# Expert result gather: a DRAM result store zeroed in advance in place of out-of-range row indices and cleared gather targets

A Trainium2 kernel in raw Bass, reviewed for correctness before it was run.

## The reference

~~~python
import jax
import jax.numpy as jnp
from jax import lax
import numpy as np
D_MODEL = 1024
BATCH = 1
SEQ = 256
DEPTH = 2
GRID_W = 64
CTX_LEN = 256
HEAD_DIM = 64
N_Q_HEADS = 12
N_KV_HEADS = 4
Q_PER_KV = N_Q_HEADS // N_KV_HEADS
ATTN_WIDTH = N_Q_HEADS * HEAD_DIM
KV_WIDTH = N_KV_HEADS * HEAD_DIM
N_FOURIER_GROUPS = 4
FOURIER_GROUP_DIM = 64
FOURIER_WIDTH = N_FOURIER_GROUPS * FOURIER_GROUP_DIM
MIX_WIDTH = ATTN_WIDTH + FOURIER_WIDTH
EVEN_IN_WIDTH = ATTN_WIDTH + 2 * KV_WIDTH + FOURIER_WIDTH
EVEN_SPLITS = (ATTN_WIDTH, ATTN_WIDTH + KV_WIDTH, ATTN_WIDTH + 2 * KV_WIDTH)
CONV_WIDTH = D_MODEL
CONV_K = 3
D_FF = 2816
N_EXPERTS = 8
TOP_K = 2
D_EXPERT = 3584
Q_BLOCK = 128
ROPE_THETA = 10000.0
ROPE_AXIS_DIM = HEAD_DIM // 2
NORM_EPS = 1e-6
N_EVEN = (DEPTH + 1) // 2
N_ODD = DEPTH // 2
kernel_name = 'hybrid_fourier_gqa_shortconv_moe_dit'
def rmsnorm(x, g):
    xf = x.astype(jnp.float32)
    y = xf * lax.rsqrt(jnp.mean(xf * xf, axis=-1, keepdims=True) + NORM_EPS)
    return (y * g.astype(jnp.float32)).astype(x.dtype)
def modulate(x, g, shift, scale):
    return rmsnorm(x, g) * (1 + scale) + shift
def axial_rope_angles(n_tokens):
    rows = n_tokens // GRID_W
    row = jnp.repeat(jnp.arange(rows, dtype=jnp.float32), GRID_W)
    col = jnp.tile(jnp.arange(GRID_W, dtype=jnp.float32), rows)
    half = ROPE_AXIS_DIM // 2
    inv_freq = ROPE_THETA ** (-jnp.arange(half, dtype=jnp.float32) / half)
    return row[:, None] * inv_freq, col[:, None] * inv_freq
def rotate_axis(x, ang):
    cos = jnp.cos(ang)[None, :, None, :]
    sin = jnp.sin(ang)[None, :, None, :]
    x1, x2 = jnp.split(x, 2, axis=-1)
    return jnp.concatenate([x1 * cos - x2 * sin, x1 * sin + x2 * cos], axis=-1)
def rope_2d(x, ang_row, ang_col):
    xf = x.astype(jnp.float32)
    out = jnp.concatenate([rotate_axis(xf[..., :ROPE_AXIS_DIM], ang_row),
                           rotate_axis(xf[..., ROPE_AXIS_DIM:], ang_col)], axis=-1)
    return out.astype(x.dtype)
def heads(t, n):
    return t.reshape(t.shape[0], t.shape[1], n, HEAD_DIM)
def gqa_attend(q, k, v):
    b, lq = q.shape[0], q.shape[1]
    n_blk = lq // Q_BLOCK
    kf = k.astype(jnp.float32)
    qb = q.reshape(b, n_blk, Q_BLOCK, N_KV_HEADS, Q_PER_KV, HEAD_DIM).transpose(1, 0, 2, 3, 4, 5)
    scale = HEAD_DIM ** -0.5
    def one_block(q_blk):
        s = jnp.einsum('bqkgd,bskd->bkgqs', q_blk.astype(jnp.float32), kf) * scale
        p = jax.nn.softmax(s, axis=-1).astype(v.dtype)
        return jnp.einsum('bkgqs,bskd->bqkgd', p, v)
    o = lax.map(one_block, qb)
    return o.transpose(1, 0, 2, 3, 4, 5).reshape(b, lq, ATTN_WIDTH)
def fourier_mix(u):
    b, l = u.shape[0], u.shape[1]
    ug = u.reshape(b, l, N_FOURIER_GROUPS, FOURIER_GROUP_DIM).astype(jnp.float32)
    z = jnp.fft.fft2(ug, axes=(1, 3), norm='ortho')
    return jnp.real(z).reshape(b, l, FOURIER_WIDTH).astype(u.dtype)
def parallel_fourier_gqa(h_lat, h_ctx, w_in, q_gain, k_gain, w_out, ang_row, ang_col, ctx_out):
    q, k, v, f = jnp.split(h_lat @ w_in, EVEN_SPLITS, axis=-1)
    q = rope_2d(rmsnorm(heads(q, N_Q_HEADS), q_gain), ang_row, ang_col)
    k = rope_2d(rmsnorm(heads(k, N_KV_HEADS), k_gain), ang_row, ang_col)
    v = heads(v, N_KV_HEADS)
    if ctx_out:
        q_c, k_c, v_c, f_c = jnp.split(h_ctx @ w_in, EVEN_SPLITS, axis=-1)
        q_c = rmsnorm(heads(q_c, N_Q_HEADS), q_gain)
    else:
        k_c, v_c = jnp.split(h_ctx @ w_in[:, ATTN_WIDTH:ATTN_WIDTH + 2 * KV_WIDTH], 2, axis=-1)
    k_c = rmsnorm(heads(k_c, N_KV_HEADS), k_gain)
    v_c = heads(v_c, N_KV_HEADS)
    attn = gqa_attend(q, jnp.concatenate([k, k_c], axis=1), jnp.concatenate([v, v_c], axis=1))
    y_lat = jnp.concatenate([attn, fourier_mix(f)], axis=-1) @ w_out
    y_ctx = None
    if ctx_out:
        attn_c = gqa_attend(q_c, k_c, v_c)
        y_ctx = jnp.concatenate([attn_c, fourier_mix(f_c)], axis=-1) @ w_out
    return y_lat, y_ctx
def short_conv3(u, w):
    up = jnp.pad(u, ((0, 0), (1, 1), (0, 0)))
    return up[:, :-2] * w[0] + up[:, 1:-1] * w[1] + up[:, 2:] * w[2]
def gated_short_conv(h, w_in, conv_w, w_out):
    b_gate, c_gate, u = jnp.split(h @ w_in, 3, axis=-1)
    return (b_gate * short_conv3(c_gate * u, conv_w)) @ w_out
def swiglu(h, w_gate, w_up, w_down):
    return (jax.nn.silu(h @ w_gate) * (h @ w_up)) @ w_down
def moe_swiglu(h, router, w_gate, w_up, w_down):
    logits = (h @ router).astype(jnp.float32)
    probs = jax.nn.softmax(logits, axis=-1)
    vals, idx = lax.top_k(probs, TOP_K)
    wts = vals / jnp.sum(vals, axis=-1, keepdims=True)
    combine = jnp.sum(jax.nn.one_hot(idx, N_EXPERTS, dtype=jnp.float32) * wts[..., None], axis=-2)
    combine = combine.astype(h.dtype)
    out = jnp.zeros_like(h)
    for e in range(N_EXPERTS):
        out = out + combine[..., e:e + 1] * swiglu(h, w_gate[e], w_up[e], w_down[e])
    return out
def _normal(key, shape, fan_in):
    return jax.random.normal(key, shape, jnp.float32) * (fan_in ** -0.5)
def setup_inputs(seed: int = 0) -> dict:
    key = jax.random.key(seed)
    ks = jax.random.split(key, 21)
    D = D_MODEL
    f32 = jnp.float32
    return {
        'x': jax.random.normal(ks[0], (BATCH, SEQ, D), f32),
        'c': jax.random.normal(ks[1], (BATCH, D), f32),
        'ctx': jax.random.normal(ks[2], (BATCH, CTX_LEN, D), f32),
        'c_ctx': jax.random.normal(ks[3], (D,), f32),
        'ada_w': _normal(ks[4], (DEPTH, D, 6 * D), D),
        'ada_b': 0.02 * jax.random.normal(ks[5], (DEPTH, 6 * D), f32),
        'norm_w': 1.0 + 0.05 * jax.random.normal(ks[6], (DEPTH, 4, D), f32),
        'e_w_in': _normal(ks[7], (N_EVEN, D, EVEN_IN_WIDTH), D),
        'e_q_gain': 1.0 + 0.05 * jax.random.normal(ks[8], (N_EVEN, HEAD_DIM), f32),
        'e_k_gain': 1.0 + 0.05 * jax.random.normal(ks[9], (N_EVEN, HEAD_DIM), f32),
        'e_w_out': _normal(ks[10], (N_EVEN, MIX_WIDTH, D), MIX_WIDTH),
        'e_ffn_gate': _normal(ks[11], (N_EVEN, D, D_FF), D),
        'e_ffn_up': _normal(ks[12], (N_EVEN, D, D_FF), D),
        'e_ffn_down': _normal(ks[13], (N_EVEN, D_FF, D), D_FF),
        'o_w_in': _normal(ks[14], (N_ODD, D, 3 * CONV_WIDTH), D),
        'o_conv_w': _normal(ks[15], (N_ODD, CONV_K, CONV_WIDTH), CONV_K),
        'o_w_out': _normal(ks[16], (N_ODD, CONV_WIDTH, D), CONV_WIDTH),
        'o_router': _normal(ks[17], (N_ODD, D, N_EXPERTS), D),
        'o_exp_gate': _normal(ks[18], (N_ODD, N_EXPERTS, D, D_EXPERT), D),
        'o_exp_up': _normal(ks[19], (N_ODD, N_EXPERTS, D, D_EXPERT), D),
        'o_exp_down': _normal(ks[20], (N_ODD, N_EXPERTS, D_EXPERT, D), D_EXPERT),
    }
def reference(x, c, ctx, c_ctx, ada_w, ada_b, norm_w, e_w_in, e_q_gain, e_k_gain, e_w_out,
              e_ffn_gate, e_ffn_up, e_ffn_down, o_w_in, o_conv_w, o_w_out, o_router,
              o_exp_gate, o_exp_up, o_exp_down):
    ang_row, ang_col = axial_rope_angles(x.shape[1])
    s_c = jax.nn.silu(c)
    s_ctx = jax.nn.silu(c_ctx)
    for i in range(DEPTH):
        even = (i % 2 == 0)
        ctx_out = any(j % 2 == 0 for j in range(i + 1, DEPTH))
        ctx_in = even or ctx_out
        g_pre_mix, g_post_mix, g_pre_ch, g_post_ch = norm_w[i, 0], norm_w[i, 1], norm_w[i, 2], norm_w[i, 3]
        sh1, sc1, gt1, sh2, sc2, gt2 = jnp.split((s_c @ ada_w[i] + ada_b[i])[:, None, :], 6, axis=-1)
        h_lat = modulate(x, g_pre_mix, sh1, sc1)
        h_ctx = None
        if ctx_in:
            csh1, csc1, cgt1, csh2, csc2, cgt2 = jnp.split(s_ctx @ ada_w[i] + ada_b[i], 6, axis=-1)
            h_ctx = modulate(ctx, g_pre_mix, csh1, csc1)
        if even:
            e = i // 2
            y_lat, y_ctx = parallel_fourier_gqa(h_lat, h_ctx, e_w_in[e], e_q_gain[e], e_k_gain[e],
                                                e_w_out[e], ang_row, ang_col, ctx_out)
        else:
            o = i // 2
            y_lat = gated_short_conv(h_lat, o_w_in[o], o_conv_w[o], o_w_out[o])
            y_ctx = gated_short_conv(h_ctx, o_w_in[o], o_conv_w[o], o_w_out[o]) if ctx_out else None
        x = x + gt1 * rmsnorm(y_lat, g_post_mix)
        if ctx_out:
            ctx = ctx + cgt1 * rmsnorm(y_ctx, g_post_mix)
        h_lat = modulate(x, g_pre_ch, sh2, sc2)
        if even:
            y_lat = swiglu(h_lat, e_ffn_gate[e], e_ffn_up[e], e_ffn_down[e])
        else:
            y_lat = moe_swiglu(h_lat, o_router[o], o_exp_gate[o], o_exp_up[o], o_exp_down[o])
        x = x + gt2 * rmsnorm(y_lat, g_post_ch)
        if ctx_out:
            h_ctx = modulate(ctx, g_pre_ch, csh2, csc2)
            if even:
                y_ctx = swiglu(h_ctx, e_ffn_gate[e], e_ffn_up[e], e_ffn_down[e])
            else:
                y_ctx = moe_swiglu(h_ctx, o_router[o], o_exp_gate[o], o_exp_up[o], o_exp_down[o])
            ctx = ctx + cgt2 * rmsnorm(y_ctx, g_post_ch)
    return x
_drawn_inputs = setup_inputs
def setup_inputs(seed=0):
    import zlib
    import numpy as np
    out = dict(_drawn_inputs(seed))
    spreads = {}
    factors = {'e_q_gain': 3.7, 'e_k_gain': 2.891}
    for name, (base, spread) in spreads.items():
        noise = np.random.default_rng([zlib.crc32(name.encode()), seed]).standard_normal(out[name].shape)
        drawn = base * np.exp(spread * noise) if base else spread * noise
        out[name] = jnp.asarray(drawn.astype(out[name].dtype))
    for name, factor in factors.items():
        out[name] = (out[name] * factor).astype(out[name].dtype)
    return out
~~~

## The kernel before

This version passed the check below.

Parts that the change does not touch are left out, as marked.

~~~python
from contextlib import ExitStack
import numpy as np
import concourse.bass as bass
from concourse import mybir
P = 128
D = 1024
KD = D // P
SEQ = 256
TB = SEQ // P
CTX = 256
NKB = (SEQ + CTX) // P
HD = 64
NQ, NKV = 12, 4
PAIRS = NQ // 2
AW, KW, FW = NQ * HD, NKV * HD, 256
FG = 64
GRID_W = 64
D_FF = 2816
NF = D_FF // P
E = 8
DE = 3584
NFE = DE // P
EPS = 1e-6
SCALE = HD ** -0.5
RING = 7
UNIT = 4096
BANK = 512
PART = 256
WIDTHS = (64, 96, 128, 144, 160, 192, 256)
WIDE = 2
TURN_AFTER = 3
BLOCKS = {64: [(0, 64)], 96: [(0, 64), (64, 32)], 128: [(0, 128)], 144: [(0, 128), (128, 32)],
          160: [(0, 128), (128, 32)],
          192: [(0, 128), (128, 64)], 256: [(0, 128), (128, 128)]}
HEAD_ORDER = [h for g in range(2) for i in range(3) for h in (6 * g + i, 6 * g + 3 + i)]
F32 = mybir.dt.float32
I32 = mybir.dt.int32
ALU = mybir.AluOpType
ACT = mybir.ActivationFunctionType
AX = mybir.AxisListType.X
ADA1_FROM = 3
def stream_order():
# ... lines 43 to 45 left out
    order += ada0[:6] + [("wout", j) for j in range(2)] + ada0[6:]
    for u in range(NF // 2):
        order.append(("gu", u))
        if u >= ADA1_FROM:
            order += ada1[u - ADA1_FROM:u - ADA1_FROM + 1] if u < ADA1_FROM + 6 else []
    order += [("down", j) for j in range(-(-NF // 4))]
    for j in range(6):
        order += [("owin", j), ada1[6 + j]]
    order += [("owout", j) for j in range(2)]
    return order
ORDER = stream_order()
AT = {what: n for n, what in enumerate(ORDER)}
BASE = len(ORDER)
GU_UNITS = NFE // 2
PER_EXPERT = GU_UNITS + NFE // 4
UNITS = BASE + E * PER_EXPERT
assert len(WIDTHS) <= 8
HALF = UNIT // 2
HALVES = 2 * PER_EXPERT
HOME = [p % (2 * RING) for p in range(HALVES)]
HOMES = max(HOME) + 1
STAYS = [HOME.count(h) for h in range(HOMES)]
STAY = [HOME[:p].count(HOME[p]) for p in range(HALVES)]
LAST_HOME = HOME[HALVES - 1]
RETURNED = 96
# ... lines 71 to 76 left out
C_ID, C_ONE, C_REV, C_PICK, C_ROWS, C_POW, C_EXP, C_TOK, C_END = 0, 128, 256, 264, 266, 270, 278, 286, 288
EMPTY = 65536.0
LAYOUTS = [(0, 64), (0, 128), (64, 32), (128, 32), (128, 64), (128, 128)]
def build(nc, stream, x_in, ctx_in, vecs, consts, rope, dft, gains, ada_b, norm_w, late, out):
    ctx = ExitStack()
    with ctx:
        def sb(name, shape, dt=F32):
            return ctx.enter_context(nc.sbuf_tensor(name, shape, dt))
        def sem(name):
            return ctx.enter_context(nc.semaphore(name))
        ring = sb("ring", [P, RING, UNIT])
        x = sb("x", [P, TB, D])
        hT = sb("hT", [P, KD, SEQ])
        xn = sb("xn", [P, TB, D])
        aT = sb("aT", [P, NFE * SEQ])
        hTe = sb("hTe", [P, KD, SEQ])
        wide_acc = sb("acc", [P, 8 * D])
        acc = wide_acc[:, 0:6 * D]
        gg = wide_acc[:, 6 * D:8 * D].rearrange("p (i d) -> p i d", i=2)
        vec = sb("vec", [P, V_END])
        cst = sb("cst", [P, C_END])
        silu_c = sb("silu_c", [P, KD, 2])
        ab = sb("ab", [P, 5, 2, KD])
        mods0 = sb("mods0", [P, 2, KD, 2])
        stat = sb("stat", [P, 128])
        eps = sb("eps", [P, 1])
        widths_at = sb("widths_at", [1, 1], I32)
        row_of = sb("row_of", [P, TB * 2])
        row_at = sb("row_at", [P, TB * 2], I32)
        token_at = sb("token_at", [P, 2, E], I32)
        rows_store = nc.dram_tensor("rows_store", (SEQ, D), F32).ap()
        row_y = sb("row_y", [P, TB * 2], I32)
        y_store = nc.dram_tensor("y_store", (SEQ * E, D), F32).ap()
        slot_table = nc.dram_tensor("slot_table", (SEQ * E, 2), F32).ap()
        ps = ctx.enter_context(nc.psum_tensor("ps", [P, 8, BANK], F32))
        ident, ones, rev = cst[:, C_ID:C_ID + P], cst[:, C_ONE:C_ONE + P], cst[:, C_REV:C_REV + E]
        pick, pick_rows = cst[:, C_PICK:C_PICK + 2], cst[:, C_ROWS:C_ROWS + 4]
        pow8 = cst[0:1, C_POW:C_POW + E]
        expert_ids, token_ids = cst[:, C_EXP:C_EXP + E], cst[:, C_TOK:C_TOK + TB]
        ctx_x = hTe[:, :, :].rearrange("p k t -> p (k t)").rearrange("p (b d) -> p b d", b=TB)
        hTc = acc[:, 4096:6144].rearrange("p (k t) -> p k t", k=KD)
        kT = acc[:, 4096:5120].rearrange("p (j t) -> p j t", j=NKV // 2)
        mod_part = xn[:, :, :].rearrange("p b (h n) -> p (b h) n", h=2)
        qT = hTe[:, 0:PAIRS, :]
        mixT = hT
        q_tok = aT[:, 0:1536].rearrange("p (b n) -> p b n", b=TB)
        k_tok = aT[:, 1536:2560].rearrange("p (b n) -> p b n", b=NKB)
        probs = xn[:, :, :].rearrange("p b (h n) -> p (b h) n", h=2)
        probsT = aT[:, 0:2048].rearrange("p (r n) -> p r n", r=4)
        v_tok = aT[:, 2560:3584].rearrange("p (b n) -> p b n", b=NKB)
        f_tok = aT[:, 3584:4096].rearrange("p (b n) -> p b n", b=TB)
        dftL = aT[:, 4096:5120].rearrange("p (b n) -> p b n", b=TB)
        dftD = aT[:, 5120:5376].rearrange("p (b n) -> p b n", b=2)
        roped = aT[:, 5376:5888]
        rope_t = aT[:, 5888:6400].rearrange("p (w c b n) -> p w c b n", w=2, c=2, b=TB)
        gain_t = aT[:, 6400:6656].rearrange("p (w c n) -> p w c n", w=2, c=2)
        rotated = aT[:, 6656:7168]
        fA = [roped, rotated]
        red_rows = rotated
        gated = hTe[:, 0:4, :]
        gated_e = hT[:, 0:4, :].rearrange("p (r k) t -> p r k t", r=2)
        aT_e = aT[:, :].rearrange("p (u b n) -> p u b n", b=2, n=256)
        conv_in = hTe[:, :, :].rearrange("p k t -> p (k t)")[:, 0:2 * (SEQ + 2)].rearrange("p (r n) -> p r n", r=2)
        conv_c = hTe[:, 4:6, :]
        conv_s = hTe[:, 6:8, :]
        y_sum = xn
        y_more = hTe[:, :, :].rearrange("p k t -> p (k t)").rearrange("p (b d) -> p b d", b=TB)
        y_slot = acc[:, 2048:4096].rearrange("p (b d) -> p b d", b=2)
        empties = aT[:, 5632:5664]
        slot_list = acc[:, 4096:4192].rearrange("p (c w) -> p c w", w=2)
        entry = acc[:, 4192:4200].rearrange("p (b j w) -> p b j w", b=TB, w=2)
        ramp = acc[:, 4304:4561]
        selT = acc[:, 4608:5120].rearrange("p (b t) -> p b t", b=2)
        sel = acc[:, 5120:5632].rearrange("p (b s) -> p b s", b=TB)
        before, beats = acc[:, 5632:5760], acc[:, 5760:5888]
        iota, iota1 = ramp[:, 0:SEQ], ramp[:, 1:SEQ + 1]
        duel = acc[:, 2048:2304].rearrange("p (b e h f) -> p b e h f", b=TB, e=E, h=2)
        router_s = acc[:, 5888:5952].rearrange("p (k e) -> p k e", e=E)
        shift_r = acc[:, 5952:6016].rearrange("p (e k) -> p e k", e=E)
        shift_sum, shift_logit = acc[:, 6016:6024], acc[:, 6024:6032]
        junk = hTe[:, :, :].rearrange("p k t -> p (k t)").rearrange("p (b d) -> p b d", b=TB)
        def small(a, n, w):
            return acc[:, 4200 + a:4200 + a + 2 * n].rearrange("p (b e) -> p b e", b=TB)[:, :, 0:w]
        logit, rank, first, second, chosen = (small(16 * i, 8, 8) for i in range(5))
        slot_of = small(80, 8, 8)
        landed = [[sem(f"landed{s}_{h}") for h in range(2)] for s in range(RING)]
        used = [sem(f"used{s}") for s in range(RING)]
        landed_more = [sem(f"landed_more{h}") for h in range(HOMES - 2 * RING)]
        given_back = [sem(f"given_back{h}") for h in range(HOMES)]
        small_in, x_in_s, ctx_in_s, tables_in = sem("small_in"), sem("x_in"), sem("ctx_in"), sem("tables_in")
        rows_in, bias_in, late_in = sem("rows_in"), sem("bias_in"), sem("late_in")
        acc_zero, tables_ok, psum_zero, eps_ok = sem("acc_zero"), sem("tables_ok"), sem("psum_zero"), sem("eps_ok")
        silu_ok, mod_sums, mod_ok = sem("silu_ok"), sem("mod_sums"), sem("mod_ok")
        dchain, achain, pchain = sem("dve_chain"), sem("act_chain"), sem("pool_chain")
        root, xn_ok, xT_ok, x_ok = sem("root"), sem("xn_ok"), sem("xT_ok"), sem("x_ok")
        hT_act, hT_dve, raw_act, raw_dve = sem("hT_act"), sem("hT_dve"), sem("raw_act"), sem("raw_dve")
        proj, square, ssum, qk_root = sem("proj"), sem("square"), sem("ssum"), sem("qk_root")
        head_ok, v_ok = sem("head_ok"), sem("v_ok")
        kT_ps, kT_ok, fA_ps, fA_ok, qT_ps, qT_ok, f_ps, f_ok = (
            sem(n) for n in ("kT_ps", "kT_ok", "fA_ps", "fA_ok", "qT_ps", "qT_ok", "f_ps", "f_ok"))
        score, negmax, prob, probT_ps, probT_ok, pv, o_ok = (
            sem(n) for n in ("score", "negmax", "prob", "probT_ps", "probT_ok", "pv", "o_ok"))
        y_ps, norm_p, mod_rows, mod_part_ok = (
            sem(n) for n in ("y_ps", "norm_p", "mod_rows", "mod_part_ok"))
        red_ps, red_ok, rows_ok, ada_acc = sem("red_ps"), sem("red_ok"), sem("rows_ok"), sem("ada_acc")
        gu_ps, silu_out, a_ok = sem("gu_ps"), sem("silu_out"), sem("a_ok")
        c_out, z_ok, conv_ps = sem("c_out"), sem("z_ok"), sem("conv_ps")
        logit_ps, exp_in, exp_out, chosen_ok, rank_ps, width_ok = (
            sem(n) for n in ("logit_ps", "exp_in", "exp_out", "chosen_ok", "rank_ps", "width_ok"))
        sel_ok, gather_ps, hTe_act, hTe_dve = (
            sem(n) for n in ("sel_ok", "gather_ps", "hTe_act", "hTe_dve"))
        e_ps, e_silu, e_a, eT_ps, eT_ok, selT_ok, ye_ps, ye_act, ye_dve, comb_ps, comb_ok = (
            sem(n) for n in ("e_ps", "e_silu", "e_a", "eT_ps", "eT_ok", "selT_ok", "ye_ps", "ye_act", "ye_dve",
                             "comb_ps", "comb_ok"))
        table_empty, entries_ok, table_s, rows_out_s, lists_in, token_at_ok, rows_back = (
            sem(n) for n in ("table_empty", "entries_ok", "table_s", "rows_out", "lists_in", "token_at_ok", "rows_back"))
        stored = sem("stored")
        router_ok, shift_ps, rows_free, hTe_wide, y_sq = (
            sem(n) for n in ("router_ok", "shift_ps", "rows_free", "hTe_wide", "y_sq"))
        returned, row_y_ok, y_back, y_more_back, y_both, rows_zero = (
            sem(n) for n in ("returned", "row_y_ok", "y_back", "y_more_back", "y_both", "rows_zero"))
        def slot(what):
            return ring[:, AT[what] % RING, :]
        def wait_landed(eng, what):
            n = AT[what]
            for h in range(2):
                eng.wait_ge(landed[n % RING][h], 16 * (n // RING + 1))
        def used_up(ins, what):
            ins.then_inc(used[AT[what] % RING], 1)
        def home_at(home):
            if home >= 2 * RING:
                at = (0, 5 * D)[home - 2 * RING]
                return wide_acc[:, at:at + HALF]
            return ring[:, ring_slot(home), home % 2 * HALF:(home % 2 + 1) * HALF]
        def home_landed(home):
            return landed_more[home - 2 * RING] if home >= 2 * RING else landed[ring_slot(home)][home % 2]
# ... lines 213 to 223 left out
        HEADS = [4, 4, 4, 4, 8, 8, 4, 4]
        hstat = sb("hstat", [P, 3, 40])
        att = sb("att", [P, 3, TB * NQ])
        rt = sb("rt", [P, 8, TB])
        def hcols(i, blk):
            c = sum(HEADS[:blk])
# ... lines 230 to 284 left out
        def _(pool):
            pool.memset(acc[:, 0:4096], 0.0).then_inc(pchain, 1)
            wait_landed(pool, ("mod", 2))
            pool.dma_start(rope_t.rearrange("p w c b n -> p (w c b n)"), rope).then_inc(tables_in, 16)
            pool.dma_start(gain_t.rearrange("p w c n -> p (w c n)"), gains.to_broadcast([P, 256])).then_inc(tables_in, 16)
            pool.wait_ge(pchain, 1)
            pool.dma_start(acc[0:1, 0:4096], ada_b[0:1, 2048:6144]).then_inc(bias_in, 16)
            wait_landed(pool, ("mod", 3))
            pool.dma_start(dftL, dft[:, 0:1024].rearrange("p (b n) -> p b n", b=TB)).then_inc(tables_in, 16)
            pool.dma_start(dftD, dft[:, 1024:1280].rearrange("p (b n) -> p b n", b=2)).then_inc(tables_in, 16)
            for i in range(2):
                pool.dma_start(gg[:, i, :], norm_w[2 * i + 1:2 * i + 2, :].to_broadcast([P, D])).then_inc(rows_in, 16)
            pool.wait_ge(red_ps, 6)
            pool.wait_ge(score, TB * NQ)
            pool.wait_ge(f_ps, 1)
            pool.memset(acc[:, :], 0.0).then_inc(pchain, 1)
            pool.wait_ge(pchain, 2)
            pool.dma_start(acc[0:1, :], ada_b[1:2, :]).then_inc(bias_in, 16)
            pool.wait_ge(head_ok, 8)
            pool.memset(empties, EMPTY).then_inc(pchain, 1)
            pool.wait_ge(pchain, 3)
            pool.dma_start(slot_table.rearrange("(p r) w -> p (r w)", p=P), empties).then_inc(table_empty, 16)
            pool.wait_ge(x_ok, 4 * TB)
            for i in range(2):
                pool.dma_start(gg[:, i, :], norm_w[4 + 2 * i + 1:4 + 2 * i + 2, :].to_broadcast([P, D])).then_inc(rows_in, 16)
            pool.wait_ge(red_ps, 13)
            pool.dma_start(ramp, late[:, 0:257]).then_inc(late_in, 16)
            pool.dma_start(acc[:, 5632:5888], late[:, 257:513]).then_inc(late_in, 16)
            pool.wait_ge(xn_ok, 5 * TB)
            pool.dma_start(rows_store.rearrange("(b p) d -> p b d", p=P), xn[:, :, :]).then_inc(rows_out_s, 16)
            pool.wait_ge(table_empty, 16)
            pool.wait_ge(entries_ok, 1)
            for b in range(TB):
                for j in range(2):
                    pool.indirect_dma_start(
                        out=slot_table, in_=entry[:, b, j, :], in_offset=None,
                        out_offset=bass.IndirectOffsetOnAxis(ap=row_at[:, 2 * b + j:2 * b + j + 1], axis=0),
                    ).then_inc(table_s, 16)
            pool.wait_ge(table_s, 16 * 2 * TB)
# ... lines 324 to 331 left out
            pool.wait_ge(lists_in, 32)
            for b, o in enumerate((1, 5)):
                last = pool.tensor_copy(token_at[:, b, :], slot_list[:, o * E:(o + 1) * E, 0])
            last.then_inc(token_at_ok, 1)
            pool.wait_ge(token_at_ok, 1)
            pool.wait_ge(rows_out_s, 16)
            def fetch_rows(e):
                if e == 1:
                    pool.wait_ge(rows_free, 1)
                pool.wait_ge(gather_ps, 4 * e)
                for b in range(TB):
                    pool.indirect_dma_start(
                        out=xn[:, b, :], out_offset=None, in_=rows_store,
                        in_offset=bass.IndirectOffsetOnAxis(ap=token_at[:, b, e:e + 1], axis=0),
                        bounds_check=SEQ - 1, oob_is_err=False).then_inc(rows_back, 16)
            fetch_rows(1)
            for o in (0, 2, 3, 4):
                load_list(o)
            for e in range(2, E):
                fetch_rows(e)
            def fetch_results(dst, j, back):
                for b in range(TB):
                    pool.indirect_dma_start(
                        out=dst[:, b, :], out_offset=None, in_=y_store,
                        in_offset=bass.IndirectOffsetOnAxis(ap=row_y[:, 2 * b + j:2 * b + j + 1], axis=0),
                        bounds_check=SEQ * E - 1, oob_is_err=False).then_inc(back, 16)
            pool.wait_ge(gather_ps, 4 * E)
            pool.memset(y_sum[:, :, :], 0.0).then_inc(rows_zero, 1)
            pool.wait_ge(rows_zero, 1)
            pool.wait_ge(row_y_ok, 1)
            pool.wait_ge(returned, RETURNED * E)
            fetch_results(y_sum, 0, y_back)
            pool.wait_ge(e_ps, E * GU_UNITS)
            pool.memset(y_more, 0.0).then_inc(rows_zero, 1)
            pool.wait_ge(rows_zero, 2)
            fetch_results(y_more, 1, y_more_back)
        @block.scalar
        def _(act):
            links = [0]
            def link(ins):
                links[0] += 1
                ins.then_inc(achain, 1)
                act.wait_ge(achain, links[0])
            def rms(src, junk, st, n):
                link(act.activation(junk, src, ACT.Square, accum_out=st[0]))
                act.activation(st[1], st[0], ACT.Sqrt, bias=eps[:, 0:1], scale=1.0 / n).then_inc(root, 1)
            act.wait_ge(small_in, 32)
            act.activation(silu_c[:, :, :], vec[:, V_C:V_C + 2 * KD].rearrange("p (k v) -> p k v", v=2),
                           ACT.Silu).then_inc(silu_ok, 1)
            act.wait_ge(eps_ok, 1)
# ... lines 382 to 486 left out
            post_pre(0, 2)
            for j in range(NF):
                act.wait_ge(gu_ps, j + 1)
                act.activation(gated[:, j % 4, :], ps[:, j % 4, 0:SEQ], ACT.Silu).then_inc(silu_out, 1)
            post_pre(1, 3)
# ... lines 492 to 507 left out
                for k in range(KD // 2):
                    if k % 2 == 0:
                        act.wait_ge(gather_ps, count + k // 2 + 1)
                    act.activation(hTe[:, k, :], ps[:, k // 2, (k % 2) * SEQ:(k % 2 + 1) * SEQ], ACT.Identity,
                                   bias=ab[:, 4, 1, k:k + 1], scale=ab[:, 4, 0, k:k + 1]).then_inc(hTe_act, 1)
            for k in range(KD // 2):
                if k % 2 == 0:
                    act.wait_ge(gather_ps, k // 2 + 1)
                act.activation(hTe[:, k, 0:P], ps[:, k // 2, (k % 2) * SEQ:(k % 2) * SEQ + P], ACT.Identity,
                               bias=ab[:, 4, 1, k:k + 1], scale=ab[:, 4, 0, k:k + 1]).then_inc(hTe_act, 1)
            act.wait_ge(width_ok, 1)
            widths = act.alloc_register("act_widths")
            which = act.alloc_register("act_which")
            act.reg_load(widths, widths_at[0:1, 0:1])
            by_slot = y_store.rearrange("(s e) d -> s e d", e=E)
            act.sem_inc(ye_act, 2)
            act.sem_inc(returned, RETURNED)
            with act.Fori(0, E) as e:
                act.reg_alu(which, widths, 7, ALU.bitwise_and)
                act.reg_alu(widths, widths, 3, ALU.logical_shift_right)
                def take_turned(u):
                    act.wait_ge(eT_ps, e * GU_UNITS + u + 1)
                    act.activation(aT_e[:, u, :, :].rearrange("p b n -> p (b n)"), ps[:, 6 + u % 2, :],
                                   ACT.Copy).then_inc(eT_ok, 1)
                def silu_units(wide):
                    for u in range(GU_UNITS):
                        act.wait_ge(e_ps, e * GU_UNITS + u + 1)
                        q = 2 * (u % 2)
                        act.activation(gated_e[:, u % 2, :, :], ps[:, q:q + 2, 0:SEQ], ACT.Silu).then_inc(e_silu, 1)
                        if u and not wide:
                            take_turned(u - 1)
# ... lines 539 to 542 left out
                with act.If_lt(which, WIDE):
                    silu_units(False)
                with act.Else():
                    with act.If(e < 1):
# ... lines 547 to 553 left out
                with act.If(e < E - 1):
                    take_gather(e * 4 + 4)
                act.wait_ge(returned, e * RETURNED + RETURNED)
                for b in (1, 0):
                    act.wait_ge(ye_ps, e * 4 + 4 - 2 * b)
                    act.activation(y_slot[:, b, 0:BANK], ps[:, 4 + 2 * b, :], ACT.Copy).then_inc(ye_act, 1)
                def store_blocks(blocks):
                    act.wait_ge(ye_act, e * 2 + 4)
                    act.wait_ge(ye_dve, e * 2 + 4)
                    count = 0
                    for b, (s0, n) in enumerate(blocks):
                        cols = D // (P // n)
                        for r in range(P // n):
                            act.dma_start(by_slot[s0:s0 + n, e, r * cols:(r + 1) * cols],
                                          y_slot[n * r:n * (r + 1), b, 0:cols]).then_inc(returned, 16)
                            count += 16
                    if count < RETURNED:
                        act.sem_inc(returned, RETURNED - count)
                def store_from(i):
                    blocks = BLOCKS[WIDTHS[i]]
# ... lines 574 to 584 left out
            for b in range(TB):
                act.wait_ge(comb_ok, 2 * b + 2)
                rms(y_sum[:, b, :], y_more[:, b, :], post_stat(3, b), D)
            for b in range(TB):
                act.wait_ge(x_ok, 6 * TB + b + 1)
# ... lines 590 to 592 left out
        def _(dve):
# ... lines 594 to 610 left out
            def shift_scale(h):
# ... lines 612 to 614 left out
                link(dve.tensor_tensor(mods0[:, :, ks, :], ps[:, 6, 0:32].rearrange("p (s k v) -> p s k v", s=2, v=2)[:, :, ks, :],
                                       b0.unsqueeze(3).to_broadcast([P, 2, KD // 2, 2]), ALU.add))
                for v in range(2):
                    dve.tensor_copy(ab[:, v, 1, ks], mods0[:, 0, ks, v])
# ... lines 619 to 655 left out
            def head_block(blk):
# ... lines 657 to 667 left out
                link(dve.tensor_tensor(heads, ps[:, blk, 0:nh * HD].rearrange("p (h d) -> p h d", d=HD),
                                       hcols(2, blk).unsqueeze(2).to_broadcast([P, nh, HD]), ALU.mult))
                if 2 <= blk < NKB:
                    dve.tensor_tensor(heads, heads, gain_t[:, 1, 0:1, :].to_broadcast([P, nh, HD]),
                                      ALU.mult).then_inc(head_ok, 1)
                    return
                b = blk % 2
                dve.tensor_tensor(roped[:, 0:nh * HD].rearrange("p (h d) -> p h d", d=HD), heads,
                                  rope_t[:, w, 0, b:b + 1, :].to_broadcast([P, nh, HD]), ALU.mult)
                for a in range(2):
                    part = dst.rearrange("p (h x a d) -> p h x a d", x=2, a=2, d=16)[:, :, :, 1 - a, :]
                    to = rotated[:, 0:nh * HD].rearrange("p (h x a d) -> p h x a d", x=2, a=2, d=16)[:, :, :, a, :]
                    tab = rope_t[:, w, 1, b, :].rearrange("p (x a d) -> p x a d", x=2, a=2)[:, :, a, :]
                    last = dve.tensor_tensor(to, part, tab.unsqueeze(1).to_broadcast([P, nh, 2, 16]), ALU.mult)
                link(last)
                dve.tensor_tensor(dst, roped[:, 0:nh * HD], rotated[:, 0:nh * HD], ALU.add).then_inc(head_ok, 1)
# ... lines 684 to 768 left out
            units1 = [(s, h) for s in range(6) for h in range(2)]
            for j in range(NF):
                dve.wait_ge(silu_out, j + 1)
                dve.tensor_tensor(aT[:, j * SEQ:(j + 1) * SEQ], gated[:, j % 4, :], ps[:, j % 4, SEQ:2 * SEQ],
                                  ALU.mult).then_inc(a_ok, 1)
                if j == 3:
# ... lines 775 to 785 left out
            for j in range(KD):
# ... lines 787 to 791 left out
                for t in (1, 2):
                    c = V_CONV + KD * t + j
                    link(dve.scalar_tensor_tensor(out=conv_s[:, r, :], in0=conv_in[:, r, t:t + SEQ],
                                                  scalar=vec[:, c:c + 1], in1=conv_s[:, r, :], op0=ALU.mult,
                                                  op1=ALU.add))
                dve.tensor_tensor(aT[:, j * SEQ:(j + 1) * SEQ], conv_s[:, r, :], ps[:, 2 * r, 0:SEQ],
                                  ALU.mult).then_inc(z_ok, 1)
                if 1 <= j < 7:
# ... lines 800 to 809 left out
            router = vec[:, V_ROUTER:V_ROUTER + KD * E].rearrange("p (k e) -> p k e", e=E)
            dve.tensor_tensor(router_s, router, ab[:, 4, 0, :].unsqueeze(2).to_broadcast([P, KD, E]), ALU.mult)
            link(dve.tensor_tensor(shift_r, router.rearrange("p k e -> p e k"),
                                   ab[:, 4, 1, :].unsqueeze(1).to_broadcast([P, E, KD]), ALU.mult))
            dve.tensor_reduce(shift_sum, shift_r, AX, ALU.add).then_inc(router_ok, 1)
            for b in range(TB):
# ... lines 816 to 823 left out
            for b in range(TB):
                dve.wait_ge(logit_ps, b + 1)
                last = dve.scalar_tensor_tensor(out=logit[:, b, :], in0=ps[:, 3 * b, 0:E],
                                                scalar=pre_stat(4, b)[2], in1=shift_logit, op0=ALU.mult, op1=ALU.add)
            link(last)
            dve.wait_ge(late_in, 32)
            others = logit.unsqueeze(2).to_broadcast([P, TB, E, E])
            selves = logit.unsqueeze(3).to_broadcast([P, TB, E, E])
            dve.tensor_tensor(duel[:, :, :, 0, :], others, selves, ALU.is_ge)
            link(dve.tensor_tensor(duel[:, :, :, 1, :], others, selves, ALU.is_gt))
            both = duel.rearrange("p b e h f -> p b (e h f)")
            link(dve.tensor_tensor(both, both, beats.unsqueeze(1).to_broadcast([P, TB, 2 * E * E]), ALU.mult))
            link(dve.tensor_reduce(rank, duel.rearrange("p b e h f -> p b e (h f)"), AX, ALU.add))
            dve.tensor_scalar(chosen, rank, 2.0, None, ALU.is_lt).then_inc(chosen_ok, 1)
            dve.tensor_scalar(first, rank, 0.0, None, ALU.is_equal)
            link(dve.tensor_scalar(second, rank, 1.0, None, ALU.is_equal))
            link(dve.tensor_tensor(rank, second, logit, ALU.mult))
            dve.tensor_reduce(rt[:, 1, :], rank, AX, ALU.add)
            link(dve.tensor_reduce(rt[:, 0, :], logit, AX, ALU.max))
            dve.tensor_tensor(rt[:, 3, :], rt[:, 1, :], rt[:, 0, :], ALU.subtract).then_inc(exp_in, 1)
            dve.wait_ge(rank_ps, 1)
# ... lines 845 to 853 left out
            wsum = hstat[0:1, 0, 0:E]
            link(dve.tensor_scalar(wsum, count, float(WIDTHS[0]), None, ALU.is_gt))
            for w in WIDTHS[1:-1]:
                link(dve.scalar_tensor_tensor(out=wsum, in0=count, scalar=float(w), in1=wsum, op0=ALU.is_gt, op1=ALU.add))
            link(dve.tensor_tensor(wsum, wsum, pow8, ALU.mult))
            link(dve.tensor_reduce(hstat[0:1, 1, 0:1], wsum, AX, ALU.add))
# ... lines 860 to 873 left out
            link(dve.tensor_scalar(rt[:, 5, :], rt[:, 4, :], 1.0, None, ALU.add))
            link(dve.reciprocal(rt[:, 6, :], rt[:, 5, :]))
            link(dve.tensor_tensor(rt[:, 7, :], rt[:, 4, :], rt[:, 6, :], ALU.mult))
            for j in range(2):
                dve.tensor_copy(entry[:, :, j, 0], token_ids)
                dve.tensor_copy(entry[:, :, j, 1], rt[:, 6 + j, :])
            link(dve.scalar_tensor_tensor(out=logit, in0=slot_of, scalar=float(E),
                                          in1=expert_ids.unsqueeze(1).to_broadcast([P, TB, E]),
                                          op0=ALU.mult, op1=ALU.add))
            link(dve.tensor_tensor(first, first, logit, ALU.mult))
            link(dve.tensor_tensor(second, second, logit, ALU.mult))
            at = row_of.rearrange("p (b j) -> p b j", j=2)
            link(dve.tensor_reduce(at[:, :, 0], first, AX, ALU.add))
            link(dve.tensor_reduce(at[:, :, 1], second, AX, ALU.add))
            dve.tensor_copy(row_at[:, :], row_of[:, :]).then_inc(entries_ok, 1)
            away = logit[:, :, 0:2]
            for j, choice in enumerate((first, second)):
                last = dve.tensor_scalar(away[:, :, j], choice[:, :, E - 1], 0.0, EMPTY, ALU.is_gt, ALU.mult)
            link(last)
            link(dve.tensor_tensor(at, at, away, ALU.add))
            dve.tensor_copy(row_y[:, :], row_of[:, :]).then_inc(row_y_ok, 1)
            dve.sem_inc(ye_dve, 2)
            widths, which, wide, list0, list1 = (
                dve.alloc_register(f"dve_{n}") for n in ("widths", "which", "wide", "list0", "list1"))
            dve.wait_ge(width_ok, 1)
            dve.reg_load(widths, widths_at[0:1, 0:1])
            def next_width():
                dve.reg_alu(widths, widths, 3, ALU.logical_shift_right)
            def weigh():
                dve.reg_alu(which, widths, 7, ALU.bitwise_and)
                dve.reg_alu(wide, which, WIDE, ALU.is_ge)
                dve.reg_alu(list0, wide, E, ALU.mult)
                dve.reg_alu(wide, which, WIDTHS.index(160), ALU.is_ge)
                dve.reg_alu(list1, which, wide, ALU.subtract)
                dve.reg_alu(wide, which, WIDE, ALU.is_lt)
                dve.reg_alu(list1, list1, wide, ALU.add)
                dve.reg_alu(list1, list1, E, ALU.mult)
                dve.reg_alu(list0, list0, E - 1, ALU.add)
                dve.reg_alu(list1, list1, E - 1, ALU.add)
                dve.wait_ge(lists_in, 16 * sum(P // n for _, n in LAYOUTS))
                for b, r in enumerate((list0, list1)):
                    at = bass.ds(dve.snap(r, min_val=0, max_val=len(LAYOUTS) * E - 1), 1)
                    last = dve.tensor_scalar(selT[:, b, :], iota, slot_list[:, at, 0], slot_list[:, at, 1],
                                             ALU.is_equal, ALU.mult)
                last.then_inc(selT_ok, 1)
            with dve.Fori(0, E) as e:
# ... lines 920 to 927 left out
                with dve.Else():
                    weigh()
                    dve.wait_ge(y_back, 16 * TB)
                    for b in range(TB):
                        last = dve.tensor_scalar(y_sum[:, b, :], y_sum[:, b, :], rt[:, 6, b:b + 1], None, ALU.mult)
                    link(last)
                    dve.wait_ge(y_more_back, 16 * TB)
                    for b in range(TB):
                        last = dve.scalar_tensor_tensor(out=y_sum[:, b, :], in0=y_more[:, b, :],
                                                        scalar=rt[:, 7, b:b + 1], in1=y_sum[:, b, :],
                                                        op0=ALU.mult, op1=ALU.add)
                    last.then_inc(y_both, 1)
                dve.wait_ge(returned, e * RETURNED + RETURNED)
                for b in (1, 0):
                    dve.wait_ge(ye_ps, e * 4 + 3 - 2 * b)
                    dve.tensor_copy(y_slot[:, b, BANK:2 * BANK], ps[:, 5 + 2 * b, :]).then_inc(ye_dve, 1)
            dve.wait_ge(y_both, 1)
            for i in range(4):
                dve.wait_ge(comb_ps, i + 1)
                part = y_sum[:, i // 2, (i % 2) * BANK:(i % 2 + 1) * BANK]
                dve.tensor_tensor(part, part, ps[:, 4 + i, :], ALU.add).then_inc(comb_ok, 1)
            for b in range(TB):
# ... lines 950 to 952 left out
                link(dve.reciprocal(st[2], st[1]))
                link(dve.scalar_tensor_tensor(out=y_more[:, b, :], in0=y_sum[:, b, :], scalar=st[2],
                                              in1=gg[:, 1, :], op0=ALU.mult, op1=ALU.mult))
                dve.tensor_tensor(x[:, b, :], x[:, b, :], y_more[:, b, :], ALU.add).then_inc(x_ok, 1)
        @block.tensor
        def _(pe):
# ... lines 959 to 1199 left out
            for j in range(4):
                gu_products(j, P, SEQ, ("gu", 0) if j == 2 else None).then_inc(gu_ps, 1)
            for j in range(4, NF):
                if j % 2 == 0:
                    wait_landed(pe, ("gu", j // 2))
                pe.wait_ge(a_ok, j - 3)
                gu_products(j, 0, SEQ, None if j % 2 else ("gu", j // 2 - 1)).then_inc(gu_ps, 1)
                if j == 5:
                    pe.wait_ge(ada_acc, 8)
# ... lines 1209 to 1214 left out
            def columns_ffn():
                pe.wait_ge(rows_ok, 2)
                pe.wait_ge(a_ok, NF)
                columns(0)
            project([("down", j) for j in range(-(-NF // 4))], 4, NF, lambda k: aT[:, k * SEQ:(k + 1) * SEQ], 3,
# ... lines 1220 to 1286 left out
            pe.matmul(ps[0:1, 4, 0:E], ones[:, 0:1], chosen[:, 0, :], start=True, stop=False)
            pe.matmul(ps[0:1, 4, 0:E], ones[:, 0:1], chosen[:, 1, :], start=False, stop=True).then_inc(rank_ps, 1)
            def gather(slots):
                for j in range(4):
# ... lines 1291 to 1505 left out
def kernel(**inputs):
# ... lines 1507 to 1559 left out
    consts = np.concatenate([np.eye(P), np.ones((P, P)), np.tile(E - np.arange(E), (P, 1)),
                             np.arange(P)[:, None] % 32 == np.arange(2),
                             np.arange(P)[:, None] == 32 * np.arange(4),
                             np.tile(8.0 ** np.arange(E), (P, 1)), np.tile(np.arange(E) - E, (P, 1)),
                             np.arange(P)[:, None] + P * np.arange(TB)], axis=1).astype(f32)
    above = np.stack([np.tril(np.ones((E, E)), -1), np.triu(np.ones((E, E)), 1)], axis=1).reshape(1, -1)
    late = np.concatenate([np.tile(np.arange(SEQ + 1), (P, 1)), np.triu(np.ones((P, P)), 1),
                           np.tile(above, (P, 1))], axis=1).astype(f32)
# ... lines 1568 to 1588 left out
    args = [nc.dram_tensor(k, v.shape, F32, kind="ExternalInput").ap() for k, v in arrays.items()]
    out = nc.dram_tensor("out", (SEQ, D), F32, kind="ExternalOutput").ap()
# ... lines 1591 to 1594 left out
~~~

## The change

Each token adds up the results of its two experts by gathering rows from `y_store`. The last expert's rows are added by a matmul instead. The earlier version pushed those rows out of range through a second index table, `row_y`, and cleared the gather targets first. This version fills `y_store` with zeros early, from a zeroed piece of `aT`, so that the gather can use `row_at` directly and the last expert's rows contribute nothing. That removes an index table, several Vector instructions and two Pool memsets from the end of the kernel.

~~~diff
--- before.py
+++ after.py
@@ -104,9 +104,8 @@
         row_of = sb("row_of", [P, TB * 2])
         row_at = sb("row_at", [P, TB * 2], I32)
         token_at = sb("token_at", [P, 2, E], I32)
         rows_store = nc.dram_tensor("rows_store", (SEQ, D), F32).ap()
-        row_y = sb("row_y", [P, TB * 2], I32)
         y_store = nc.dram_tensor("y_store", (SEQ * E, D), F32).ap()
         slot_table = nc.dram_tensor("slot_table", (SEQ * E, 2), F32).ap()
         ps = ctx.enter_context(nc.psum_tensor("ps", [P, 8, BANK], F32))
         ident, ones, rev = cst[:, C_ID:C_ID + P], cst[:, C_ONE:C_ONE + P], cst[:, C_REV:C_REV + E]
@@ -141,9 +140,9 @@
         conv_s = hTe[:, 6:8, :]
         y_sum = xn
         y_more = hTe[:, :, :].rearrange("p k t -> p (k t)").rearrange("p (b d) -> p b d", b=TB)
         y_slot = acc[:, 2048:4096].rearrange("p (b d) -> p b d", b=2)
-        empties = aT[:, 5632:5664]
+        zeros, empties = aT[:, 5120:6144], aT[:, 6144:6176]
         slot_list = acc[:, 4096:4192].rearrange("p (c w) -> p c w", w=2)
         entry = acc[:, 4192:4200].rearrange("p (b j w) -> p b j w", b=TB, w=2)
         ramp = acc[:, 4304:4561]
         selT = acc[:, 4608:5120].rearrange("p (b t) -> p b t", b=2)
@@ -192,10 +191,10 @@
             sem(n) for n in ("table_empty", "entries_ok", "table_s", "rows_out", "lists_in", "token_at_ok", "rows_back"))
         stored = sem("stored")
         router_ok, shift_ps, rows_free, hTe_wide, y_sq = (
             sem(n) for n in ("router_ok", "shift_ps", "rows_free", "hTe_wide", "y_sq"))
-        returned, row_y_ok, y_back, y_more_back, y_both, rows_zero = (
-            sem(n) for n in ("returned", "row_y_ok", "y_back", "y_more_back", "y_both", "rows_zero"))
+        returned, y_zero, y_back, y_more_back, y_both = (
+            sem(n) for n in ("returned", "y_zero", "y_back", "y_more_back", "y_both"))
         def slot(what):
             return ring[:, AT[what] % RING, :]
         def wait_landed(eng, what):
             n = AT[what]
@@ -300,11 +299,15 @@
             pool.memset(acc[:, :], 0.0).then_inc(pchain, 1)
             pool.wait_ge(pchain, 2)
             pool.dma_start(acc[0:1, :], ada_b[1:2, :]).then_inc(bias_in, 16)
             pool.wait_ge(head_ok, 8)
+            pool.memset(zeros, 0.0).then_inc(pchain, 1)
             pool.memset(empties, EMPTY).then_inc(pchain, 1)
-            pool.wait_ge(pchain, 3)
+            pool.wait_ge(pchain, 4)
             pool.dma_start(slot_table.rearrange("(p r) w -> p (r w)", p=P), empties).then_inc(table_empty, 16)
+            pool.wait_ge(gu_ps, NF)
+            pool.dma_start(y_store.rearrange("(p r) d -> p r d", p=P),
+                           zeros.unsqueeze(1).to_broadcast([P, SEQ * E // P, D])).then_inc(y_zero, 16)
             pool.wait_ge(x_ok, 4 * TB)
             for i in range(2):
                 pool.dma_start(gg[:, i, :], norm_w[4 + 2 * i + 1:4 + 2 * i + 2, :].to_broadcast([P, D])).then_inc(rows_in, 16)
             pool.wait_ge(red_ps, 13)
@@ -352,19 +355,14 @@
             def fetch_results(dst, j, back):
                 for b in range(TB):
                     pool.indirect_dma_start(
                         out=dst[:, b, :], out_offset=None, in_=y_store,
-                        in_offset=bass.IndirectOffsetOnAxis(ap=row_y[:, 2 * b + j:2 * b + j + 1], axis=0),
-                        bounds_check=SEQ * E - 1, oob_is_err=False).then_inc(back, 16)
+                        in_offset=bass.IndirectOffsetOnAxis(ap=row_at[:, 2 * b + j:2 * b + j + 1], axis=0),
+                    ).then_inc(back, 16)
             pool.wait_ge(gather_ps, 4 * E)
-            pool.memset(y_sum[:, :, :], 0.0).then_inc(rows_zero, 1)
-            pool.wait_ge(rows_zero, 1)
-            pool.wait_ge(row_y_ok, 1)
             pool.wait_ge(returned, RETURNED * E)
             fetch_results(y_sum, 0, y_back)
             pool.wait_ge(e_ps, E * GU_UNITS)
-            pool.memset(y_more, 0.0).then_inc(rows_zero, 1)
-            pool.wait_ge(rows_zero, 2)
             fetch_results(y_more, 1, y_more_back)
         @block.scalar
         def _(act):
             links = [0]
@@ -519,8 +517,9 @@
             widths = act.alloc_register("act_widths")
             which = act.alloc_register("act_which")
             act.reg_load(widths, widths_at[0:1, 0:1])
             by_slot = y_store.rearrange("(s e) d -> s e d", e=E)
+            act.wait_ge(y_zero, 16)
             act.sem_inc(ye_act, 2)
             act.sem_inc(returned, RETURNED)
             with act.Fori(0, E) as e:
                 act.reg_alu(which, widths, 7, ALU.bitwise_and)
@@ -885,15 +884,10 @@
             at = row_of.rearrange("p (b j) -> p b j", j=2)
             link(dve.tensor_reduce(at[:, :, 0], first, AX, ALU.add))
             link(dve.tensor_reduce(at[:, :, 1], second, AX, ALU.add))
             dve.tensor_copy(row_at[:, :], row_of[:, :]).then_inc(entries_ok, 1)
-            away = logit[:, :, 0:2]
-            for j, choice in enumerate((first, second)):
-                last = dve.tensor_scalar(away[:, :, j], choice[:, :, E - 1], 0.0, EMPTY, ALU.is_gt, ALU.mult)
-            link(last)
-            link(dve.tensor_tensor(at, at, away, ALU.add))
-            dve.tensor_copy(row_y[:, :], row_of[:, :]).then_inc(row_y_ok, 1)
             dve.sem_inc(ye_dve, 2)
+            dve.wait_ge(y_zero, 16)
             widths, which, wide, list0, list1 = (
                 dve.alloc_register(f"dve_{n}") for n in ("widths", "which", "wide", "list0", "list1"))
             dve.wait_ge(width_ok, 1)
             dve.reg_load(widths, widths_at[0:1, 0:1])
~~~

## The check

The check is the build for the chip, then a run in the instruction-level simulator with its race detector on. The run must end, and the outputs must be finite and agree with the reference within bounds. The ways it can end:

A. it passes
B. a data race: two accesses to the same memory (SBUF, PSUM or DRAM) that nothing orders, a PSUM bank conflict among them
C. a semaphore race: a wait that different increments can meet, or an increment or clear that is not ordered with a wait and can change what the wait sees
D. deadlock or hang: instructions wait on each other for ever, whether the build finds the cycle, the simulator stops, or the run times out
E. NaN or inf turns up in an output or on the way
F. wrong values: finite, but they differ from the reference by more than the check allows
G. a read of memory that was never written or still holds another tile's data, or an access out of bounds
H. the build refuses the kernel: no space, an operand or instruction that the hardware rules do not allow, or a check of the builder such as low-precision accumulation
I. the chip stops the program with an error

## The review, before the run

**Where `zeros` lives.** The new buffer is `zeros, empties = aT[:, 5120:6144], aT[:, 6144:6176]`. Its other users, in time order, are:

- `dftD` (5120:5376), `roped` (5376:5888) and the first part of `rope_t` (5888:6400), all from the attention phase. Pool waits for `score` 24, `f_ps` 1 and `head_ok` 8 before the memset. `head_ok` 8 closes `rope_t`. `dftD` and the Fourier use of `roped` rest on `f_ps` 1 being the last Fourier product, which the hidden lines must confirm.
- The layer 0 FFN. Vector writes `aT[:, j * SEQ:(j + 1) * SEQ]` for `j in range(NF)`. NF is 2816/128 = 22, so the writes cover columns 0 to 5632. Step j=20 writes 5120:5376 and j=21 writes 5376:5632. **Both lie inside `zeros`.** The old `empties` began at 5632, exactly past the FFN.
- The layer 1 convolution writes only 0:2048.
- The experts' `aT_e` covers all 7168 columns. `dve.wait_ge(y_zero, 16)` and `act.wait_ge(y_zero, 16)` stand before the expert loops, so this use is closed.

**What orders the FFN with `zeros`.** There are two unordered pairs with Vector's FFN writes.

1. Pool `memset(zeros, 0.0)` against Vector's j=20 and j=21 writes. The memset increments `pchain`, and in the visible code only Pool waits on `pchain`. The `bias_in` DMA was issued before the memset. The next signals that Pool gives are `table_empty`, which Pool itself waits for, and `y_zero`, which Vector waits for only before the expert loop. No path leads from the memset to the FFN writes.
2. The `y_store` fill reads `zeros` after `pool.wait_ge(gu_ps, NF)`. `gu_ps` 22 says that PE finished the products of j=21. The Vector multiply of j=21 comes after that, behind `silu_out` 22. PE waits only for `a_ok` j-3 = 18 before j=21, so j=20 may also be pending. The fill moves 2048 × 4 KiB = 8 MiB, so it is still reading `zeros` when Vector writes 5120:5632. Nothing makes Vector wait for `y_zero` there.

Even with lucky timing, half of each source row would hold FFN activations. The last expert's rows of `y_store` would then be nonzero in columns 0:512, and the gather would add them to the output. A wait on `a_ok` would not mend this, because the zeros are already overwritten. The buffer must lie at or above column 5632, and 1024 columns do fit there. That holds with the memset before the FFN and the fill after it, as here.

**Checked and found sound.**

- The fill DMA has a 128-partition source with a zero step over 16 rows, and the destination names each element once. The Trainium skill, "DMA: Bandwidth & Descriptors", allows a repeated source. Shapes match: 2048/128 = 16 rows of D.
- `pchain` counts: acc, acc, zeros, empties make 4, and the wait is for 4.
- Fill against expert stores: Activation waits for `y_zero` 16 before any store. Pool's gather follows `returned` 768, which comes after Activation's initial increment. The total of 96 + 7·96 fits a last expert that does not store.
- Removed clears: `row_at` is always in range, so both gathers write every row of `y_sum` and `y_more`. `gather_ps` 32 and `e_ps` 112 still guard the reuse of `xn` and `hTe`.
- `row_at` is ready, since Pool already waited for `entries_ok`. `row_y_ok` and `rows_zero` have no visible user left.
- Deadlock: `gu_ps` 22 needs nothing that Pool issues after that wait. Layer 1's `rows_in` loads come later.

The least trustworthy place is `zeros` at 5120:6144 against FFN blocks 20 and 21. The race detector should report either the memset or the fill DMA against Vector's write before any output is compared.

A 3%, B 89%, C 1%, D 1%, E 1%, F 4%, G 0.5%, H 0.5%, I 0%.

Forecast: B

## The result

The version failed with a data race.

~~~text
RaceCondition: Single-core race (core 0)
WRITE(aT) without proper synchronization with prior op WRITE(aT) which is Pool instruction #15, but this WRITE is only synchronized with Pool instructions through #13.
Prior Instruction I-606 :  PL Memset wait:S[head_ok]>=8 out=[dt.float32@aT_set+5120:[[7168, 128], [1, 1024]]] mode=Const constant=0  update:S[pool_chain]++1
Current Instruction I-2096 : DVE TensorTensor wait:S[silu_out]>=21 out=[dt.float32@aT_set+5120:[[7168, 128], [1, 256]]] in=[dt.float32@hTe_set:[[2048, 128], [1, 256]], dt.float32@ps_set+256:[[4096, 128], [1, 256]]] op=AluOpType.mult  update:S[a_ok]++1
~~~

## The repair

A later version passed the same check. Against the failing version:

~~~diff
--- before.py
+++ after.py
@@ -135,19 +135,19 @@
         gated = hTe[:, 0:4, :]
         gated_e = hT[:, 0:4, :].rearrange("p (r k) t -> p r k t", r=2)
         aT_e = aT[:, :].rearrange("p (u b n) -> p u b n", b=2, n=256)
         conv_in = hTe[:, :, :].rearrange("p k t -> p (k t)")[:, 0:2 * (SEQ + 2)].rearrange("p (r n) -> p r n", r=2)
         conv_c = hTe[:, 4:6, :]
         conv_s = hTe[:, 6:8, :]
         y_sum = xn
         y_more = hTe[:, :, :].rearrange("p k t -> p (k t)").rearrange("p (b d) -> p b d", b=TB)
         y_slot = acc[:, 2048:4096].rearrange("p (b d) -> p b d", b=2)
-        zeros, empties = aT[:, 5120:6144], aT[:, 6144:6176]
+        zeros, empties = aT[:, 5632:6656], aT[:, 5632:5664]
         slot_list = acc[:, 4096:4192].rearrange("p (c w) -> p c w", w=2)
         entry = acc[:, 4192:4200].rearrange("p (b j w) -> p b j w", b=TB, w=2)
         ramp = acc[:, 4304:4561]
         selT = acc[:, 4608:5120].rearrange("p (b t) -> p b t", b=2)
         sel = acc[:, 5120:5632].rearrange("p (b s) -> p b s", b=TB)
         before, beats = acc[:, 5632:5760], acc[:, 5760:5888]
         iota, iota1 = ramp[:, 0:SEQ], ramp[:, 1:SEQ + 1]
         duel = acc[:, 2048:2304].rearrange("p (b e h f) -> p b e h f", b=TB, e=E, h=2)
         router_s = acc[:, 5888:5952].rearrange("p (k e) -> p k e", e=E)
@@ -294,22 +294,24 @@
             for i in range(2):
                 pool.dma_start(gg[:, i, :], norm_w[2 * i + 1:2 * i + 2, :].to_broadcast([P, D])).then_inc(rows_in, 16)
             pool.wait_ge(red_ps, 6)
             pool.wait_ge(score, TB * NQ)
             pool.wait_ge(f_ps, 1)
             pool.memset(acc[:, :], 0.0).then_inc(pchain, 1)
             pool.wait_ge(pchain, 2)
             pool.dma_start(acc[0:1, :], ada_b[1:2, :]).then_inc(bias_in, 16)
             pool.wait_ge(head_ok, 8)
+            pool.memset(empties, EMPTY).then_inc(pchain, 1)
+            pool.wait_ge(pchain, 3)
+            pool.dma_start(slot_table.rearrange("(p r) w -> p (r w)", p=P), empties).then_inc(table_empty, 16)
+            pool.wait_ge(table_empty, 16)
             pool.memset(zeros, 0.0).then_inc(pchain, 1)
-            pool.memset(empties, EMPTY).then_inc(pchain, 1)
             pool.wait_ge(pchain, 4)
-            pool.dma_start(slot_table.rearrange("(p r) w -> p (r w)", p=P), empties).then_inc(table_empty, 16)
             pool.wait_ge(gu_ps, NF)
             pool.dma_start(y_store.rearrange("(p r) d -> p r d", p=P),
                            zeros.unsqueeze(1).to_broadcast([P, SEQ * E // P, D])).then_inc(y_zero, 16)
             pool.wait_ge(x_ok, 4 * TB)
             for i in range(2):
                 pool.dma_start(gg[:, i, :], norm_w[4 + 2 * i + 1:4 + 2 * i + 2, :].to_broadcast([P, D])).then_inc(rows_in, 16)
             pool.wait_ge(red_ps, 13)
             pool.dma_start(ramp, late[:, 0:257]).then_inc(late_in, 16)
             pool.dma_start(acc[:, 5632:5888], late[:, 257:513]).then_inc(late_in, 16)
~~~

## Which parts matter

Each of these was run through the same check:

- only the part of the repair at lines 144 to 144 (from `zeros, empties = aT[:, 5120:6144], aT[:, 6144:6176]`) of the failing version: failed with a data race, as before
- only the part of the repair at lines 303 to 306 (from `pool.memset(zeros, 0.0).then_inc(pchain, 1)`) of the failing version: failed with a data race, as before

## Why

**The fault.** The failing line is `zeros, empties = aT[:, 5120:6144], aT[:, 6144:6176]`. The layer 0 FFN writes its activations with `dve.tensor_tensor(aT[:, j * SEQ:(j + 1) * SEQ], ...)` for `j in range(NF)`. NF is 2816/128 = 22 and SEQ is 256, so these writes cover columns 0 to 5632. Columns 5120 to 5632 belong to both. The former `empties = aT[:, 5632:5664]` began exactly where the FFN ends.

**How the message comes about.** Pool clears `zeros` after `pool.wait_ge(head_ok, 8)`, and the memset increments `pchain`. In the code shown only Pool waits on `pchain`. Vector waits for `y_zero` only before the expert loop, long after the FFN. So no wait that leads to the FFN writes depends on that memset.

The tool names both sides. The prior instruction is the Pool memset at `aT_set+5120` with 1024 columns. The current one is the Vector product that waits for `S[silu_out]>=21`. The code waits for `j + 1`, so this is j = 20, and 20 × 256 = 5120. It is the first FFN block inside `zeros`.

A missing wait is not the whole fault. Even with the memset ordered first, blocks 20 and 21 overwrite half of `zeros`. The `y_store` fill starts only after `pool.wait_ge(gu_ps, NF)`, so it could copy activations instead of zeros.

**The repair.** Its new first line is `zeros, empties = aT[:, 5632:6656], aT[:, 5632:5664]`. It moves `zeros` past the FFN, so the reported pair no longer shares a byte. That cures the overlap.

The move alone still failed with a data race. It places `empties` inside `zeros`, while the old order issues `pool.memset(zeros, 0.0)` and then `pool.memset(empties, EMPTY)` with no wait between them. These two writes share columns 5632 to 5664. The message of that run is not printed, but this is the overlapping pair that the second part puts in order. In that order the first 32 columns could also end as `EMPTY` when the fill reads them.

The second part clears `empties` first, waits for `pchain` 3, sends the slot table, waits for `table_empty` 16, and only then clears `zeros`. This orders the two memsets. It also orders the slot-table DMA's read before `zeros` overwrites the same bytes. Alone it also failed, which fits, since `zeros` then still covers 5120 to 6144.

Both parts are therefore needed. The second serves the sharing that the first introduces, not the reported race itself. A likely reason for the sharing is that `rotated`, also used as `red_rows`, starts at 6656. From 5632 to 6656 there are exactly 1024 columns, too few for 1024 and 32 side by side.

**Not settled.** Only one report is printed, so the race of the fill DMA with blocks 20 and 21 was not shown. The message gives the memset of `zeros` as Pool instruction #15; which Pool instruction bears the number 13 is not counted out. Whether `red_rows` is live at that time lies in omitted lines.

## On a chip

It would most likely do harm on a chip: no wait keeps the activations written to columns 5120 to 5632 from being copied into `y_store`, and the gather would then add them for tokens that chose the last expert. A memset that ran late could instead wipe activations before the down product reads them. This rests on the code and on the Trainium skill, "Trainium Architecture — The Big Picture", which calls unsynchronised access to shared memory by independent engines a real hazard; no chip run is shown.

## The review in hindsight

The forecast was right, and the first pair it listed is the one the tool reported. The deciding step was to list the other users of the `zeros` columns by column range and put numbers on the FFN: "NF is 2816/128 = 22, so the writes cover columns 0 to 5632", with j=20 at 5120. It then followed `pchain` and `y_zero` to their waiters and found none before the FFN writes.

One gap is in its remark on a remedy, which is right but incomplete: "The buffer must lie at or above column 5632, and 1024 columns do fit there." It did not place `empties`, which at 6144:6176 would fall inside a `zeros` at 5632:6656. `rotated`, which is `red_rows` as well and starts at 6656, lies outside the buffer it reviewed and so was not in its list, but it matters for the remedy. Counting 1024 + 32 columns against the 1024 between 5632 and 6656 would have shown that, if the columns of `rotated` cannot be used, the two buffers do not fit there side by side, and that sharing space needs an order between them. The run of the move alone, with shared columns, failed with a data race.

## What to carry to other kernels

When a scratch view of a shared buffer grows or moves, write down the column range of every other view and of every indexed write, with the loop's last index worked out. Compare that with the time from the first write of the scratch to its last read, not only with the moment it is filled. When a fix lays two scratch views over each other, order their writes and the DMAs that read them as well: here the move alone and the reordering alone each still raced.
